# A change to a kernel

A Trainium2 kernel in Tile for eight cores. Each change is traced through the code before it is run; then its result is given, and at the end why.

## The inputs

From the reference program:

~~~python
D_MODEL = 1024
BATCH = 1
SEQ = 1024
DEPTH = 1
CTX_LEN = 256
GRID_W = 64
HEAD_DIM = 64
GQA_HEADS = 8
GQA_KV_HEADS = 2
GQA_GROUP = GQA_HEADS // GQA_KV_HEADS
DIFF_HEADS = 4
DIFF_V_DIM = 2 * HEAD_DIM
MIX_WIDTH = GQA_HEADS * HEAD_DIM + DIFF_HEADS * DIFF_V_DIM
A_Q_COLS = GQA_HEADS * HEAD_DIM
A_KV_COLS = GQA_KV_HEADS * HEAD_DIM
B_QK_COLS = DIFF_HEADS * 2 * HEAD_DIM
B_V_COLS = DIFF_HEADS * DIFF_V_DIM
QKV_COLS = A_Q_COLS + 2 * A_KV_COLS + 2 * B_QK_COLS + B_V_COLS
Q_BLOCK = 128
ROPE_THETA = 10000.0
N_EXPERTS = 32
TOP_K = 4
D_FF = D_MODEL
SWIGLU_ALPHA = 1.702
SWIGLU_LIMIT = 7.0
EXPERT_BLOCK = 128
N_MOD = 6
EPS = 1e-6
kernel_name = 'hybrid_gqa_diffattn_moe_dit_layer'
_drawn_inputs = setup_float32
def setup_float32(seed: int = 0) -> dict:
    key = jax.random.key(0)
    ks = jax.random.split(key, 21)
    f32 = jnp.float32
    nrm = lambda k, shape, s: jax.random.normal(k, shape, f32) * s
    return {
        'x': nrm(ks[0], (BATCH, SEQ, D_MODEL), 1.0),
        'c': nrm(ks[1], (BATCH, D_MODEL), 1.0),
        'ctx': nrm(ks[2], (BATCH, CTX_LEN, D_MODEL), 1.0),
        'c_ctx': nrm(ks[3], (D_MODEL,), 1.0),
        'w_ada': nrm(ks[4], (DEPTH, D_MODEL, N_MOD * D_MODEL), 0.5 * D_MODEL ** -0.5),
        'b_ada': nrm(ks[5], (DEPTH, N_MOD * D_MODEL), 0.02),
        'g_attn': 1.0 + nrm(ks[6], (DEPTH, D_MODEL), 0.05),
        'w_qkv': nrm(ks[7], (DEPTH, D_MODEL, QKV_COLS), D_MODEL ** -0.5),
        'gqa_q_norm': 1.0 + nrm(ks[8], (DEPTH, HEAD_DIM), 0.05),
        'gqa_k_norm': 1.0 + nrm(ks[9], (DEPTH, HEAD_DIM), 0.05),
        'diff_lambda': nrm(ks[10], (DEPTH, 4, HEAD_DIM), 0.1),
        'diff_subln': 1.0 + nrm(ks[11], (DEPTH, DIFF_V_DIM), 0.05),
        'w_o': nrm(ks[12], (DEPTH, MIX_WIDTH, D_MODEL), MIX_WIDTH ** -0.5),
        'g_ffn': 1.0 + nrm(ks[13], (DEPTH, D_MODEL), 0.05),
        'w_router': nrm(ks[14], (DEPTH, D_MODEL, N_EXPERTS), D_MODEL ** -0.5),
        'b_router': nrm(ks[15], (DEPTH, N_EXPERTS), 0.01),
        'w_in': nrm(ks[16], (DEPTH, N_EXPERTS, D_MODEL, 2 * D_FF), D_MODEL ** -0.5),
        'b_in': nrm(ks[17], (DEPTH, N_EXPERTS, 2 * D_FF), 0.02),
        'w_out': nrm(ks[18], (DEPTH, N_EXPERTS, D_FF, D_MODEL), D_FF ** -0.5),
        'b_out': nrm(ks[19], (DEPTH, N_EXPERTS, D_MODEL), 0.02),
        'g_final': 1.0 + nrm(ks[20], (D_MODEL,), 0.05),
    }
def setup_float32(seed=0):
    import zlib
    import numpy as np
    out = dict(_drawn_inputs(seed))
    spreads = {}
    factors = {'g_attn': 5.981,
     'gqa_q_norm': 8.0,
     'gqa_k_norm': 8.0,
     'diff_lambda': 3.655,
     'diff_subln': 3.831,
     'b_router': 21.079,
     'b_in': 23.407,
     'b_out': 29.661,
     'g_ffn': 3.292}
    for name, (base, spread) in spreads.items():
        noise = np.random.default_rng([zlib.crc32(name.encode()), seed]).standard_normal(out[name].shape)
        drawn = base * np.exp(spread * noise) if base else spread * noise
        out[name] = __import__('jax').numpy.asarray(drawn.astype(out[name].dtype))
    for name, factor in factors.items():
        out[name] = (out[name] * factor).astype(out[name].dtype)
    return out
def setup_inputs():
    return {k: jnp.asarray(v).astype(jnp.bfloat16) for k, v in setup_float32(0).items()}
~~~

## The kernel

This version passes the check below. Parts that the changes do not touch are left out, as marked.

~~~python
import math
import numpy as np
import concourse.bass as bass
from concourse import mybir
from concourse.engine_type import EngineType
F32 = mybir.dt.float32
BF = mybir.dt.bfloat16
FR = mybir.dt.float32r
F16 = mybir.dt.float16
U32 = mybir.dt.uint32
ALU = mybir.AluOpType
AF = mybir.ActivationFunctionType
AX = mybir.AxisListType
GROUPS = [list(range(8))]
EPS = 1e-6
CAP = 192
BLKS = [(0, 128), (128, 64)]
def input_shard_spec():
    ex = ("core_a", "core_b", "hbm")
    return {
        "w_in": (None, ex, None, None),
        "b_in": (None, ex, None),
        "w_out": (None, ex, None, None),
        "b_out": (None, ex, None),
    }
def _tables():
    rows = 1024 // 64
    row = np.repeat(np.arange(rows, dtype=np.float32), 64)
    col = np.tile(np.arange(64, dtype=np.float32), rows)
    inv = 10000.0 ** (-np.arange(16, dtype=np.float32) / 16)
    ang = np.stack([row[:, None] * inv, col[:, None] * inv], axis=1).astype(np.float32)
    cos, sin = np.cos(ang), np.sin(ang)
    c = np.stack([cos, cos], axis=2).reshape(1024, 64)
    s = np.stack([-sin, sin], axis=2).reshape(1024, 64)
    f = lambda a: a.reshape(8, 128, 64).transpose(1, 0, 2).reshape(128, 512)
    return np.concatenate([f(c), f(s)], axis=1).astype(np.float32)
def _consts():
    p = np.arange(128, dtype=np.float32)[:, None]
    return np.concatenate(
        [
            np.eye(128, dtype=np.float32),
            np.tile(np.arange(1, CAP + 1, dtype=np.float32)[None, :], (128, 1)),
# ... lines 43 to 45 left out
            np.tile(np.arange(8, dtype=np.float32)[None, :], (128, 1)),
# ... lines 47 to 50 left out
def kernel(tc, ins, outs):
    nc = tc.nc
    V, A, P, T, S = nc.vector, nc.scalar, nc.gpsimd, nc.tensor, nc.sync
# ... lines 54 to 60 left out
    NCST = 128 + CAP + 3 + 8 + 128
    modrow_d = nc.dram_tensor("modrow", [32, 128], F32)
    h2_d = nc.dram_tensor("h2all", [1024, 1024], BF)
    y_d = nc.dram_tensor("ypart", [1280, 1024], BF)
    with tc.sbuf_pool(name="arena", bufs=1) as ar, tc.sbuf_pool(name="sm", bufs=1) as sm, tc.sbuf_pool(
        name="wk", bufs=2
    ) as wk:
        def at(name, shape, dt, off):
            return ar.tile(shape, dt, name=name, tag=name, offset=off)
        x_sb = at("x_sb", [128, 10, 1024], BF, 0)
        xT = at("xT", [128, 8, 1280], FR, 20480)
        wx = at("wx", [128, 8, 448], FR, 61440)
        wcx = at("wcx", [128, 8, 384], FR, 75776)
        wq = at("wq", [128, 8, 448], BF, 88064)
        rows = at("rows", [128, 10, 448], F32, 95232)
        TC = at("TC", [128, 8, 2, 64], F32, 113152)
        TS = at("TS", [128, 8, 2, 64], F32, 117248)
# ... lines 78 to 82 left out
        vec = sm.tile([18, 128], BF, name="vec")
        vec2 = sm.tile([76, 128], BF, name="vec2")
        gq = sm.tile([128, 2, 64], BF, name="gq")
        idf = sm.tile([128, 128], F32, name="idf")
        xo = sm.tile([128, 1024], BF, name="xo")
        tabs = at("tabs", [128, 2, 8, 64], F32, 139776)
        cst = sm.tile([128, NCST - 128], F32, name="cst")
        dl = sm.tile([128, 4, 64], BF, name="dl")
        subg = sm.tile([128, 128], BF, name="subg")
        brt = sm.tile([128, 32], BF, name="brt")
        wrt = sm.tile([128, 8, 32], BF, name="wrt")
        idb = sm.tile([128, 128], BF, name="idb")
        idr = sm.tile([128, 128], FR, name="idr")
        idh = sm.tile([128, 128], F16, name="idh")
        trih = sm.tile([128, 128], F16, name="trih")
        onesh = sm.tile([128, 128], F16, name="onesh")
        half = sm.tile([128, 32], F32, name="half")
        zt = sm.tile([128, 1024], BF, name="zt")
        warm = sm.tile([128, 1], F32, name="warm")
        iota1 = cst[:, 0:CAP]
        pcol = cst[:, CAP : 1 + CAP]
        trash = [cst[:, 1 + CAP : 2 + CAP], cst[:, 2 + CAP : 3 + CAP]]
        jrow = cst[:, 3 + CAP : 11 + CAP]
        vcol = sm.tile([128, 76], F32, name="vcol")
        vc = sm.tile([128, 18], F32, name="vc")
        va = sm.tile([128, 10, 65], F16, name="va")
        vb = sm.tile([128, 10, 129], F16, name="vb")
        lam = sm.tile([128, 1], F32, name="lam")
        ss = sm.tile([128, 10], F32, name="ss")
        rs = sm.tile([128, 10], F32, name="rs")
        mods = sm.tile([128, 8, 5], F32, name="mods")
        m2r = sm.tile([4, 128], F32, name="m2r")
        av = sm.tile([128, 2, 8], F32, name="av")
        shh = sm.tile([128, 2, 8], F16, name="shh")
        bx = sm.tile([128, 448], F32, name="bx")
        bc = sm.tile([128, 384], F32, name="bc")
        s2 = sm.tile([128, 10, 2], F32, name="s2")
        r2 = sm.tile([128, 10, 2], F32, name="r2")
        mxp = sm.tile([128, 2, 8, 2], F32, name="mxp")
        mxb = sm.tile([128, 16 + 128], BF, name="mxb")
        m1x = sm.tile([128, 5], F32, name="m1x")
        def rsqrt(dst, src, n, scale):
            tmp = wk.tile([128, n], F32, name="rsq", tag=f"rsq{n}")
            V.tensor_scalar(tmp[:], src, scale, EPS, op0=ALU.mult, op1=ALU.add)
            P.tensor_tensor(dst, tmp[:], half[:, 0:n], ALU.pow)
# ... lines 128 to 137 left out
        def wchunk(e, kind, h):
            i = len(chunks)
            ct = at(f"wc{i}", [128, 8, 512] if kind < 2 else [128, 4, 1024], BF, 69632 + 8192 * (i % 10))
            if kind < 2:
                src = w_in[e, :, kind * 1024 + h * 512 : kind * 1024 + h * 512 + 512].rearrange("(k p) c -> p k c", p=128)
            else:
                src = w_out[e, h * 512 : h * 512 + 512, :].rearrange("(k p) c -> p k c", p=128)
            S.dma_start(out=ct[:], in_=src)
            chunks.append(ct)
            return ct
        def load_expert(e):
            d = {}
            for h in range(2):
                d[0, h] = wchunk(e, 0, h)
                d[1, h] = wchunk(e, 1, h)
            d[2, 0] = wchunk(e, 2, 0)
            d[2, 1] = wchunk(e, 2, 1)
            return d
        ORDER = {EngineType.PE, EngineType.Activation, EngineType.DVE, EngineType.SP}
        with tc.manual_schedule(engines=ORDER):
# ... lines 158 to 167 left out
            def wq_load(lo, w, src):
                return S.dma_start(out=wq[:, :, lo : lo + w], in_=wqv[:, :, bass.ds(src, w)])
            wq_load(64, 64, kv * 64 + 512)
            wq_load(192, 64, pid * 64 + 1280)
            S.dma_start(out=vec2[0:8, :], in_=ins["g_attn"][0].rearrange("(a b) -> a b", b=128))
            wq_load(256, 64, kv * 64 + 640)
            wq_load(320, 128, dh * 128 + 1792)
            V.memset(warm[:], 0.0)
            V.memset(s2[:], 1.0)
            A.activation(warm[:], warm[:], AF.Exp)
            P.memset(half[:], -0.5)
            P.memset(onesh[:], 1.0)
            for c in range(2):
                V.memset(qT[c][64:128, :].bitcast(F32), 0.0)
                P.memset(kT[c][64:128, :].bitcast(F32), 1.0)
            V.tensor_copy(idb[:], idf[:])
            V.tensor_copy(idr[:], idf[:])
            psa = tc.psum_pool(name="psa", bufs=1, reuse_waits="tile")
            pp = psa.__enter__()
            banks = dict(tp=(0, 1), mm=(2,), qkv=(3, 4), tq=(5, 6), sp=(0, 2), st=(4, 5, 6), po=(7,), a=(7,), b=(0, 1), h=(2, 3), c=(4,))
            turn = {}
            def pt_(name, shape, dt, tag):
                k = turn[tag] = turn.get(tag, -1) + 1
                bk = banks[tag]
                return pp.tile(shape, dt, name=f"{name}_{tag}{k}", tag=f"{name}_{tag}{k}", offset=2048 * bk[k % len(bk)])
            vps = pt_("vps", [128, 18], BF, "tp")
            T.transpose(vps[:], vec[:], idb[0:18, 0:18])
            V.tensor_copy(vc[:], vps[:])
            e1 = sm.tile([128, 16], F32, name="e1")
            A.activation(e1[:], vc[:, 0:16], AF.Exp, scale=-1.0)
            V.tensor_scalar(e1[:], e1[:], 1.0, None, op0=ALU.add)
            V.reciprocal(e1[:], e1[:])
            sf = sm.tile([128, 2, 8], F32, name="sf")
            V.tensor_tensor(sf[:].rearrange("p v k -> p (v k)"), vc[:, 0:16], e1[:], ALU.mult)
            sc4 = sm.tile([128, 8, 4], BF, name="sc4")
# ... lines 203 to 205 left out
            )
            mp = pt_("mp", [128, 2, 4], F32, "mm")
            for i in range(2):
                for k in range(8):
                    T.matmul(mp[:, i, :], wa1[:, k, i * 128 : i * 128 + 128], sc4[:, k, :], start=k == 0, stop=k == 7)
            m1s = sm.tile([128, 2, 4], F32, name="m1s")
            V.tensor_copy(m1s[:], mp[:])
            m1 = m1x[:, 0:4].rearrange("p (a b) -> p a b", a=2)
            V.tensor_tensor(m1, m1s[:, :, 0:2], m1s[:, :, 2:4], ALU.add)
            m1i = V.tensor_tensor(m1, m1, vc[:, 16:18].unsqueeze(2).to_broadcast([128, 2, 2]), ALU.add)
            scr = at("scr", [128, 1024], BF, 95232)
            A.activation(scr[:], xo[:], AF.Square, accum_out=m1x[:, 4:5])
# ... lines 218 to 221 left out
            tc.add_manual_dep(
# ... lines 223 to 235 left out
            S.dma_start(out=tabs[:], in_=tab[:, :].rearrange("p (a t f) -> p a t f", a=2, t=8))
            S.dma_start(out=vec2[8:12, :], in_=b_ada[bass.ds(pid * 512 + 2048, 512)].rearrange("(a b) -> a b", b=128))
            S.dma_start(out=vec2[12:76, :], in_=b_in.rearrange("e (a b) -> (e a) b", b=128))
            S.dma_start(out=wa2[:], in_=w_ada[:, bass.ds(pid * 512 + 2048, 512)].rearrange("(k p) c -> p k c", p=128))
            S.dma_start(out=cst[:], in_=cst_d[:, 128:NCST])
            S.dma_start(out=dl[:], in_=ins["diff_lambda"][0].partition_broadcast(128))
            S.dma_start(out=subg[:], in_=ins["diff_subln"][0].partition_broadcast(128))
            S.dma_start(out=brt[:], in_=ins["b_router"][0].partition_broadcast(128))
            S.dma_start(out=wrt[:], in_=ins["w_router"][0].rearrange("(k p) c -> p k c", p=128))
            P.memset(va[:, :, 64:65], 1.0)
            P.memset(vb[:, :, 128:129], 1.0)
            P.memset(mxb[:], 0.0)
            P.memset(zt[:], 0.0)
            P.tensor_copy(idh[:], idf[:])
            def xpose(t):
                tp = pt_("tp", [128, 8, 128], BF, "tp")
                for k in range(8):
                    T.transpose(tp[:, k, :], x_sb[:, t, k * 128 : k * 128 + 128], idb[:])
                (V.tensor_copy if t % 2 else A.copy)(xT[:, :, t * 128 : t * 128 + 128], tp[:])
            for t in range(2):
                xpose(t)
            for t in range(2):
                A.activation(scr[:], x_sb[:, t, :], AF.Square, accum_out=ss[:, t : t + 1])
            gps = pt_("gps", [128, 8], BF, "tp")
            T.transpose(gps[:], vec2[0:8, :], idb[0:8, 0:8])
            V.tensor_copy(vcol[:, 0:8], gps[:])
            md = sm.tile([128, 16, 2], F32, name="md")
            V.tensor_copy(md[:].rearrange("p (r i) v -> p r (i v)", i=2), mods[:, :, 0:4])
# ... lines 264 to 268 left out
            def bias(v, bt, c0):
                bp = pt_("bp", [128, 448], F32, "mm")
                for k in range(8):
                    T.matmul(
                        bp[:, 0 : 448 - c0],
                        shh[:, v, k : k + 1].to_broadcast([128, 128]),
                        wq[:, k, c0:448],
                        start=k == 0,
                        stop=k == 7,
                    )
                V.tensor_copy(bt[:], bp[:, 0 : 448 - c0]) if v else A.copy(bt[:], bp[:, 0 : 448 - c0])
            bias(1, bc, 64)
            for k in range(8):
                if k % 3 != 2:
                    A.mul(wcx[:, k, :], wq[:, k, 64:448], av[:, 1, k : k + 1])
                else:
                    V.tensor_scalar(wcx[:, k, :], wq[:, k, 64:448], av[:, 1, k : k + 1], None, op0=ALU.mult)
            bias(0, bx, 0)
            for k in range(8):
                if k < 2:
                    P.tensor_scalar(wx[:, k, :], wq[:, k, :], av[:, 0, k : k + 1], None, op0=ALU.mult)
                elif k < 5:
                    V.tensor_scalar(wx[:, k, :], wq[:, k, :], av[:, 0, k : k + 1], None, op0=ALU.mult)
                else:
                    A.mul(wx[:, k, :], wq[:, k, :], av[:, 0, k : k + 1])
            for g in range(2):
                P.tensor_tensor(
                    TC[:, :, g, :], tabs[:, 0], gq[:, g, :].unsqueeze(1).to_broadcast([128, 8, 64]), ALU.mult
                )
                for h in range(2):
                    for a in range(2):
                        lo, sw = a * 32 + h * 16, a * 32 + (1 - h) * 16
                        P.tensor_tensor(
                            TS[:, :, g, lo : lo + 16],
                            tabs[:, 1, :, lo : lo + 16],
                            gq[:, g, sw : sw + 16].unsqueeze(1).to_broadcast([128, 8, 16]),
                            ALU.mult,
                        )
            rv = rows[:].rearrange("p t (c f) -> p t c f", f=64)
            ev = [0]
            def heads_t(t0, t1, chs):
                n = t1 - t0
                for ch in chs:
                    tq = pt_("tq", [128, 512], F32, "tq")
                    for j in range(n):
                        T.matmul(tq[0:64, j * 128 : j * 128 + 128], qk[:, t0 + j, ch, :], idr[:], start=True, stop=True)
                    off = (t0 if ch % 2 else t0 - 2) * 128
                    dst = (kT if ch % 2 else qT)[ch // 2]
                    A.copy(dst[0:64, off : off + n * 128], tq[0:64, 0 : n * 128])
            def rope(t0, half_, tab_c, tab_s):
                c0 = 128 * half_
                t1_ = at(f"ropa{t0}{half_}", [128, 4, 128], F32, 12288 if half_ else (0, 4096)[t0 // 6])
                t2_ = at(f"ropb{t0}{half_}", [128, 4, 128], F32, 14336 if half_ else (2048, 6144)[t0 // 6])
                rr = rows[:, t0 : t0 + 4, c0 : c0 + 128]
                P.tensor_tensor(
# ... lines 324 to 328 left out
                if half_:
# ... lines 330 to 332 left out
                    for h in range(2):
                        for c in range(2):
                            V.tensor_tensor(o5[:, :, c, :, h, :], r5[:, :, c, :, 1 - h, :], s5[:, :, :, h, :], ALU.mult)
                else:
                    r5 = rr.rearrange("p t (b h f) -> p t b h f", h=2, f=16)
                    o5 = t2_[:].rearrange("p t (b h f) -> p t b h f", h=2, f=16)
# ... lines 339 to 347 left out
            jk = sm.tile([128, 64], F32, name="jk")
            def project(t):
                c0 = 64 if t < 2 else 0
                w = wcx if t < 2 else wx
                ps = pt_("ps", [128, 448], F32, "qkv")
                for k in range(8):
                    T.matmul(ps[:, 0 : 448 - c0], xT[:, k, t * 128 : t * 128 + 128], w[:, k, :], start=k == 0, stop=k == 7)
                V.scalar_tensor_tensor(
                    rows[:, t, c0:448],
                    ps[:, 0 : 448 - c0],
                    rs[:, t : t + 1],
                    (bc if t < 2 else bx)[:],
                    op0=ALU.mult,
                    op1=ALU.add,
# ... lines 362 to 364 left out
            def norms(t0, t1):
                rsqrt(
                    r2[:, t0:t1].rearrange("p a b -> p (a b)"),
                    s2[:, t0:t1].rearrange("p a b -> p (a b)"),
                    2 * (t1 - t0),
                    1.0 / 64,
                )
            def rope_b(t0):
                u = t0 - 2
                rope(t0, 1, tabs[:, 0, u : u + 4].unsqueeze(2).to_broadcast([128, 4, 2, 64]), tabs[:, 1, u : u + 4])
            def rope_a(t0):
                u = t0 - 2
                nv = rv[:, t0 : t0 + 4, 0:2, :]
                V.tensor_tensor(nv, nv, r2[:, t0 : t0 + 4].unsqueeze(3).to_broadcast([128, 4, 2, 64]), ALU.mult)
                rope(t0, 0, TC[:, u : u + 4], TS[:, u : u + 4])
            def values(t0, t1):
                P.tensor_copy(va[:, t0:t1, 0:64], rv[:, t0:t1, 4, :])
                A.copy(vb[:, t0:t1, 0:128], rows[:, t0:t1, 320:448])
            project(0)
            project(1)
# ... lines 385 to 400 left out
            project(4)
            vps2f = pt_("vps2f", [128, 68], F32, "mm")
            T.matmul(vps2f[:], vec2[:], idb[0:76, 8:76], start=True, stop=True)
            V.tensor_copy(vcol[:, 8:76], vps2f[:])
            mp2 = pt_("mp2", [128, 4, 2], F32, "mm")
            for i in range(4):
                for k in range(8):
                    T.matmul(mp2[:, i, :], wa2[:, k, i * 128 : i * 128 + 128], sc4[:, k, 0:4:2], start=k == 0, stop=k == 7)
            m2s = sm.tile([128, 4, 2], F32, name="m2s")
            V.tensor_copy(m2s[:], mp2[:])
            m2 = sm.tile([128, 4], F32, name="m2")
# ... lines 412 to 416 left out
            norms(2, 6)
            m2p = pt_("m2p", [4, 128], F32, "mm")
            T.transpose(m2p[:], m2[:], idf[:])
            V.tensor_copy(m2r[:], m2p[:])
# ... lines 421 to 434 left out
            send = [sm.tile([128, 8, w], F16, name=f"send{w}") for w in (64, 128)]
            recv = [sm.tile([128, 8, w], F16, name=f"recv{w}") for w in (64, 128)]
            order = [(1, 0), (1, 1), (0, 0), (0, 1)]
            pts = [at(f"pt{n}", [128, 10, 512], F16, 10240 * (n % 2)) for n in range(4)]
            def row_max(s, j):
                c, h = order[s]
                i = 4 * h + 2 * (j // 3)
                sp = pt_("sp", [128, 1024], F32, "sp")
                if j % 3 < 2:
                    q = i + j % 3
                    for n in range(2):
                        T.matmul(
                            sp[:, n * 512 : n * 512 + 512],
                            qT[c][:, q * 128 : q * 128 + 128],
                            kT[c][:, n * 512 : n * 512 + 512],
                            start=True,
                            stop=True,
                        )
                    V.tensor_reduce(mxp[:, c, q, 0:1], sp[:], axis=AX.X, op=ALU.max)
                else:
                    for n in range(2):
                        T.matmul(
                            sp[:, n * 256 : n * 256 + 256],
                            qT[c][:, (i + n) * 128 : (i + n) * 128 + 128],
                            kT[c][:, 1024:1280],
# ... lines 460 to 462 left out
                    V.tensor_reduce(
                        mxp[:, c, i : i + 2, 1],
                        sp[:, 0:512].rearrange("p (n f) -> p n f", n=2),
                        axis=AX.X,
                        op=ALU.max,
                    )
            def set_max(s):
                c, h = order[s]
                j = c * 8 + 4 * h
                V.tensor_tensor(
                    mxb[:, 64 + j : 68 + j], mxp[:, c, 4 * h : 4 * h + 4, 0], mxp[:, c, 4 * h : 4 * h + 4, 1], ALU.max
                )
                rp = pt_("rp", [128, 512], F32, "st")
                for n in range(4):
                    T.matmul(rp[:, n * 128 : n * 128 + 128], mxb[:, j + n : j + n + 128], idb[:], start=True, stop=True)
                A.mul(qT[c][64:65, h * 512 : h * 512 + 512], rp[64:65, :], -1.0)
            def weigh(s, kt):
                c, h = order[s]
                st = pt_("st", [128, 512], F32, "st")
                T.matmul(
                    st[:], kT[c][:, kt * 128 : kt * 128 + 128], qT[c][:, h * 512 : h * 512 + 512], start=True, stop=True
                )
                A.activation(pts[s][:, kt, :], st[:], AF.Exp, scale=0.125)
            def mix_v(s, i):
                c, h = order[s]
                v, dv = ((va, 64), (vb, 128))[c]
                po = pt_("po", [128, 129], F32, "po")
                for kt in range(10):
                    T.matmul(
                        po[:, 0 : dv + 1], pts[s][:, kt, i * 128 : i * 128 + 128], v[:, kt, :], start=kt == 0, stop=kt == 9
                    )
                rec = wk.tile([128, 1], F32, name="rec", tag="rec")
                V.reciprocal(rec[:], po[:, dv : dv + 1])
                V.tensor_scalar(send[c][:, 4 * h + i, :], po[:, 0:dv], rec[:], None, op0=ALU.mult)
            def exchange(c):
                with tc.collective(replica_groups=GROUPS, shared_outs=[recv[c][:]], sems=1) as cc:
                    inc = cc.remote_dma_broadcast_einops(
                        recv[c][:], send[c][:], remote_sem=cc.sems[0], rearrange="R p S f -> S p R f"
                    )
                    cc.wait_inc(cc.sems[0], inc, acquire=[recv[c][:]])
            mix = at("mix", [128, 1024], F16, 167584)
            mixT = at("mixT", [128, 8, 128], F16, 169632)
            dd = at("dd", [128, 4, 128], F32, 158368)
            sqd = at("sqd", [128, 4, 128], F32, 160416)
            s4 = sm.tile([128, 4], F32, name="s4")
            r4 = sm.tile([128, 4], F32, name="r4")
            A2 = rowb[:, 2, :]
            wrf = sm.tile([128, 8, 32], FR, name="wrf")
            def diff_mix():
                V.scalar_tensor_tensor(dd[:], recv[1][:, 1:8:2, :], lam[:], recv[1][:, 0:8:2, :], op0=ALU.mult, op1=ALU.add)
                for hh in range(4):
                    A.activation(sqd[:, hh, :], dd[:, hh, :], AF.Square, accum_out=s4[:, hh : hh + 1])
                rsqrt(r4[:], s4[:], 4, 1.0 / 128)
                V.tensor_scalar(r4[:], r4[:], 1.0 - (0.8 - 0.6 * math.exp(0.0)), None, op0=ALU.mult)
                for hh in range(4):
                    V.scalar_tensor_tensor(
                        mix[:, 512 + hh * 128 : 640 + hh * 128],
                        dd[:, hh, :],
                        r4[:, hh : hh + 1],
                        subg[:],
                        op0=ALU.mult,
                        op1=ALU.mult,
                    )
            pieces = [(s, j) for s in range(4) for j in range(6)]
            def more_max(n):
                for _ in range(n):
                    if pieces:
                        row_max(*pieces.pop(0))
# ... lines 531 to 533 left out
            values(6, 10)
            more_max(2)
            rope_a(6)
            more_max(2)
            heads_t(6, 10, (1, 0))
            S.dma_start(out=wo[:], in_=ins["w_o"][0].rearrange("(k p) c -> p k c", p=128))
            S.dma_start(
                out=rowb[:].rearrange("p a b -> p (a b)"),
                in_=modrow_d[:, :].flatten().partition_broadcast(128),
            )
            S.dma_start(out=gff[:], in_=ins["g_ffn"][0].partition_broadcast(128))
            S.dma_start(out=gfi[:], in_=ins["g_final"][:].partition_broadcast(128))
            S.dma_start(out=boutb[:], in_=b_out.partition_broadcast(128))
            S.dma_start(
                out=y_d[:, :].rearrange("(a p) d -> p a d", p=128), in_=zt[:].unsqueeze(1).to_broadcast([128, 10, 1024])
            )
            wts = [load_expert(0)]
            more_max(2)
            lp = sm.tile([128, 2, 64], F32, name="lp")
            ls = sm.tile([128, 2], F32, name="ls")
            set_max(0)
            more_max(2)
            lam_init = 0.8 - 0.6 * math.exp(0.0)
            for s in range(4):
                for kt in range(10):
                    weigh(s, kt)
                    if kt in (0, 1, 3, 4, 6, 7):
                        more_max(1)
                    if s < 3 and kt == 6:
                        set_max(s + 1)
                    if s > 0 and kt in (2, 4, 6, 8):
                        mix_v(s - 1, kt // 2 - 1)
                    if s == 0 and kt == 8:
                        V.tensor_tensor(lp[:], dl[:, 0:4:2, :], dl[:, 1:4:2, :], ALU.mult)
                        V.tensor_reduce(ls[:], lp[:], axis=AX.X, op=ALU.add)
                        A.activation(ls[:], ls[:], AF.Exp)
                        V.tensor_tensor(lam[:], ls[:, 1:2], ls[:, 0:1], ALU.subtract)
                        V.tensor_scalar(lam[:], lam[:], -lam_init, None, op0=ALU.add)
                if s == 2:
                    exchange(1)
                    V.scalar_tensor_tensor(A2, A2, 1.0, gff[:], op0=ALU.add, op1=ALU.mult)
                    P.tensor_copy(wrf[:], wrt[:])
            for i in range(4):
                mix_v(3, i)
            exchange(0)
            diff_mix()
            gtok = sm.tile([128, 8, 4], F32, name="gtok")
            h2 = at("h2", [128, 1024], FR, 154272)
            h2b = [at(f"h2b{n}", [128, 512], BF, 162464 + 1024 * n) for n in range(2)]
            h2T = at("h2T", [128, 8, 128], FR, 158368)
            pws = [pt_(f"pw{n}", [128, 512], F32, "b") for n in range(2)]
            def project_out(kk):
                mt = pt_("mt", [128, 4, 128], F16, "a")
                for k in range(4):
                    kx = 4 * kk + k
                    T.transpose(mt[:, k, :], mix[:, kx * 128 : kx * 128 + 128], idh[:])
                V.tensor_copy(mixT[:, 4 * kk : 4 * kk + 4], mt[:])
                for n in range(2):
                    for k in range(4 * kk, 4 * kk + 4):
                        T.matmul(
                            pws[n][:], mixT[:, k, :], wo[:, k, n * 512 : n * 512 + 512], start=k == 4, stop=k == 3
                        )
            project_out(1)
            A.copy(mix[:, 0:512].rearrange("p (r f) -> p r f", r=8), recv[0][:])
            project_out(0)
            s1 = sm.tile([128, 2], F32, name="s1")
            r1 = sm.tile([128, 1], F32, name="r1")
# ... lines 601 to 610 left out
            V.tensor_tensor(xa[:, 512:1024], x1[:, 512:1024], A2[:, 512:1024], ALU.mult)
            lg = pt_("lg", [128, 32], F32, "c")
            for n in range(2):
                sl = slice(n * 512, n * 512 + 512)
                V.scalar_tensor_tensor(h2[:, sl], xa[:, sl], r1[:], rowb[:, 1, sl], op0=ALU.mult, op1=ALU.add)
                A.copy(h2b[n][:], h2[:, sl].bitcast(F32))
            for n in range(2):
                ht = pt_("ht", [128, 4, 128], F32, "h")
                for k in range(4):
                    kx = 4 * n + k
                    T.matmul(ht[:, k, :], h2[:, kx * 128 : kx * 128 + 128], idr[:], start=True, stop=True)
                (V.tensor_copy if n else A.copy)(h2T[:, 4 * n : 4 * n + 4], ht[:])
                for k in range(4 * n, 4 * n + 4):
                    T.matmul(lg[:], h2T[:, k, :], wrf[:, k, :], start=k == 0, stop=k == 7)
            def gather_h(n):
                sl = slice(n * 512, n * 512 + 512)
                with tc.collective(replica_groups=GROUPS, shared_outs=[h2_d[:, sl]], sems=1) as cc:
                    inc = cc.remote_dma_broadcast_einops(
                        h2_d[:, sl], h2b[n][:], remote_sem=cc.sems[0], repeat="R p f -> S (R p) f"
                    )
                    cc.wait_inc(cc.sems[0], inc, acquire=[h2_d[:, sl]])
            gather_h(0)
            lgs = sm.tile([128, 32], F32, name="lgs")
            V.tensor_tensor(lgs[:], lg[:], brt[:], ALU.add)
            m8 = sm.tile([128, 8], F32, name="m8")
            V.max(m8[:], lgs[:])
            ngm = sm.tile([128, 1], F32, name="ngm")
            V.tensor_scalar(ngm[:], m8[:, 0:1], -1.0, None, op0=ALU.mult)
            ex = sm.tile([128, 32], F32, name="ex")
            A.activation(ex[:], lgs[:], AF.Exp, bias=ngm[:])
            gsum = sm.tile([128, 1], F32, name="gsum")
            V.scalar_tensor_tensor(ex[:], lgs[:], m8[:, 3:4], ex[:], op0=ALU.is_ge, op1=ALU.mult, accum_out=gsum[:])
            V.reciprocal(gsum[:], gsum[:])
            V.tensor_scalar(ex[:], ex[:], gsum[:], None, op0=ALU.mult)
            with tc.collective(replica_groups=GROUPS, shared_outs=[gtok[:]], sems=1) as cc:
                inc = cc.remote_dma_broadcast_einops(
                    gtok[:], ex[:], remote_sem=cc.sems[0], rearrange="R p (S e) -> S p R e", sizes=dict(e=4)
                )
                cc.wait_inc(cc.sems[0], inc, acquire=[gtok[:]])
            gather_h(1)
            psa.__exit__(None, None, None)
            ptok = sm.tile([128, 8, 4], F32, name="ptok")
            mskh = sm.tile([128, 8, 4], F16, name="mskh")
            meta = sm.tile([128, 8, 4, 3], F16, name="meta")
            P.tensor_copy(trih[:], cst[:, 11 + CAP : 139 + CAP])
            P.tensor_copy(meta[:, :, :, 0], pcol.unsqueeze(2).to_broadcast([128, 8, 4]))
            P.tensor_copy(meta[:, :, :, 1], jrow.unsqueeze(2).to_broadcast([128, 8, 4]))
            with tc.psum_pool(name="ps4", bufs=1, reuse_waits="tile") as pp:
                V.tensor_scalar(mskh[:], gtok[:], 0.0, None, op0=ALU.is_gt)
                V.tensor_copy(meta[:, :, :, 2], gtok[:])
                cp = pp.tile([128, 8, 4], F32, name="cp")
                T.matmul(cp[:], trih[:], mskh[:], start=True, stop=False)
                for j in range(7):
                    T.matmul(
                        cp[:, j + 1 : 8, :],
                        onesh[:],
                        mskh[:, j : j + 1, :].to_broadcast([128, 7 - j, 4]),
                        start=False,
                        stop=j == 6,
                    )
                V.tensor_tensor(ptok[:], cp[:], mskh[:], ALU.mult)
        wts += [load_expert(e) for e in range(1, 4)]
        with tc.psum_pool(name="ps5", bufs=2, reuse_waits="tile") as pp, tc.psum_pool(
            name="ps5b", bufs=3, reuse_waits="tile"
        ) as pf:
            nslot = [0]
            def ew(name, shape, dt, off):
                nslot[0] += 1
                return at(f"{name}_{nslot[0]}", shape, dt, off)
            def dispatch(e):
                b = e % 2
                base = 154272 if b else 0
                sh = ew("S", [128, 8, CAP], F16, base)
                V.tensor_tensor(
                    sh[:],
                    iota1.unsqueeze(1).to_broadcast([128, 8, CAP]),
                    ptok[:, :, e : e + 1].to_broadcast([128, 8, CAP]),
                    ALU.is_equal,
                )
                r = []
                for bi, (b0, bn) in enumerate(BLKS):
                    mpp = pp.tile([128, 3], F32, name="mpp", tag="mpp")
                    for j in range(8):
                        T.matmul(mpp[0:bn, :], sh[:, j, b0 : b0 + bn], meta[:, j, e, :], start=j == 0, stop=j == 7)
                    ms = wk.tile([128, 3], F32, name="ms", tag=f"ms{bi}")
                    V.tensor_copy(ms[0:bn], mpp[0:bn])
                    idf_ = wk.tile([128, 2], F32, name="idx_f", tag=f"idxf{bi}")
                    V.scalar_tensor_tensor(
                        idf_[0:bn, 0:1], ms[0:bn, 1:2], 128.0, ms[0:bn, 0:1], op0=ALU.mult, op1=ALU.add
                    )
                    ig = wk.tile([128, 1], U32, name="ig", tag=f"ig{bi}")
                    V.tensor_scalar(ig[0:bn], idf_[0:bn, 0:1], -1.0, 0.0, op0=ALU.add, op1=ALU.max)
                    xg = ew("xg", [128, 1024], BF, base + 3072 + 2048 * bi)
                    P.indirect_dma_start(
                        out=xg[0:bn, :],
                        out_offset=None,
                        in_=h2_d[:, :],
                        in_offset=bass.IndirectOffsetOnAxis(ap=ig[0:bn, 0:1], axis=0),
                    )
                    V.scalar_tensor_tensor(
                        idf_[0:bn, 1:2], ms[0:bn, 0:1], 0.0, trash[bi][0:bn], op0=ALU.is_equal, op1=ALU.mult
                    )
                    isx = wk.tile([128, 1], U32, name="isx", tag=f"isx{bi}")
                    V.scalar_tensor_tensor(
                        isx[0:bn], idf_[0:bn, 0:1], -1.0, idf_[0:bn, 1:2], op0=ALU.add, op1=ALU.add
                    )
                    r.append((ms, isx, xg))
                return base, r
            def ffn(e, wt, disp):
                base, r = disp
                xgT = ew("xgT", [128, 8, CAP], BF, base + 7168)
                for kk in range(2):
                    tpx = pp.tile([128, 4, CAP], BF, name="tpx", tag="tpx")
                    for k in range(4):
                        for bi, (b0, bn) in enumerate(BLKS):
                            kx = kk * 4 + k
                            T.transpose(tpx[:, k, b0 : b0 + bn], r[bi][2][0:bn, kx * 128 : kx * 128 + 128], idb[0:bn, 0:bn])
                    (A.copy if kk else V.tensor_copy)(xgT[:, kk * 4 : kk * 4 + 4, :], tpx[:])
                act = ew("act", [128, 8, CAP], BF, base + 10240)
                for f in range(8):
                    h, fo = f // 4, (f % 4) * 128
                    hp = pf.tile([128, 2, CAP], F32, name="hp", tag="hp")
# ... lines 733 to 737 left out
                    xgl = wk.tile([128, CAP], F32, name="xgl")
# ... lines 739 to 741 left out
                    xl = wk.tile([128, CAP], F32, name="xl")
                    V.tensor_scalar(xl[:], hp[:, 1, :], bl1[:, e * 8 + f : e * 8 + f + 1], 8.0, op0=ALU.add, op1=ALU.min)
                    th = wk.tile([128, CAP], F32, name="th")
                    A.activation(th[:], xgl[:], AF.Tanh, scale=0.851)
                    tt = wk.tile([128, CAP], F32, name="tt")
                    V.scalar_tensor_tensor(tt[:], th[:], 1.0, xgl[:], op0=ALU.add, op1=ALU.mult)
                    V.scalar_tensor_tensor(act[:, f, :], xl[:], -6.0, tt[:], op0=ALU.max, op1=ALU.mult)
                for bi, (b0, bn) in enumerate(BLKS):
# ... lines 750 to 752 left out
                    for n in range(2):
                        sl = slice(n * 512, n * 512 + 512)
                        yp = pp.tile([128, 512], F32, name="yp", tag="mpp")
# ... lines 756 to 761 left out
                        )
                        A.mul(yb[0:bn, sl], ys[0:bn, sl], ms[0:bn, 2:3])
                    P.indirect_dma_start(
                        out=y_d[:, :],
                        out_offset=bass.IndirectOffsetOnAxis(ap=isx[0:bn, 0:1], axis=0),
                        in_=yb[0:bn, :],
                        in_offset=None,
                        compute_op=ALU.add,
                    )
            bl1 = sm.tile([128, 32], F32, name="bl1")
            V.tensor_scalar(
                bl1[:].rearrange("p (e f) -> p e f", e=4),
                vcol[:, 12:76].rearrange("p (e g f) -> p e g f", e=4, g=2)[:, :, 1, :],
                1.0,
                None,
                op0=ALU.add,
            )
            disp = dispatch(0)
            for e in range(4):
                nxt = dispatch(e + 1) if e < 3 else None
                ffn(e, wts[e], disp)
                disp = nxt
        sq9 = at("sq9", [128, 1024], F32, 0)
        s9 = sm.tile([128, 2], F32, name="s9")
        with tc.psum_pool(name="ps6", bufs=2, reuse_waits="tile") as pp:
            yrs = [at(f"yr{n}", [128, 8, 512], BF, 20480 + 8192 * n) for n in range(2)]
            with tc.collective(replica_groups=GROUPS, shared_outs=[y[:] for y in yrs], sems=2) as cc:
                incs = [
                    cc.remote_dma_broadcast_einops(
                        yrs[n][:],
                        y_d[0:1024, n * 512 : n * 512 + 512],
                        remote_sem=cc.sems[n],
                        rearrange="R (S p) f -> S p R f",
                        sizes=dict(p=128),
                    )
                    for n in range(2)
# ... lines 798 to 800 left out
            for n in range(2):
                sl = slice(n * 512, n * 512 + 512)
                yf = pp.tile([128, 512], F32, name="yf", tag="yf")
# ... lines 804 to 810 left out
            r9 = sm.tile([128, 1], F32, name="r9")
# ... lines 812 to 828 left out
~~~

## The check

Each version is built for the chip and then run in the instruction-level simulator with its race detector on. The run must end, and the outputs must be finite and agree with the reference within bounds. A version can fail by a data race, a semaphore race, a deadlock, NaN or inf, wrong values, a read of memory that it has not written, or a refusal by the build. The simulator fills memory that was never written with NaN and refuses most reads of bytes that still belong to an earlier tile. Tile gives a tile its slot at its first write; tiles of one tag take their slots in the order in which the code first writes them, while other ready work may be reordered; a deadlock over slots is found when the kernel is built.

## Change 1, to the kernel above

~~~diff
--- before.py
+++ after.py
@@ -184,7 +184,7 @@
             V.tensor_copy(idr[:], idf[:])
             psa = tc.psum_pool(name="psa", bufs=1, reuse_waits="tile")
             pp = psa.__enter__()
-            banks = dict(tp=(0, 1), mm=(2,), qkv=(3, 4), tq=(5, 6), sp=(0, 2), st=(4, 5, 6), po=(7,), a=(7,), b=(0, 1), h=(2, 3), c=(4,))
+            banks = dict(tp=(0, 1), mm=(2, 7), qkv=(3, 4), tq=(5, 6), sp=(0, 2), st=(4, 5, 6), po=(7,), pe=(0, 1, 2, 3), a=(7,), b=(0, 1), h=(2, 3), c=(4,))
             turn = {}
             def pt_(name, shape, dt, tag):
                 k = turn[tag] = turn.get(tag, -1) + 1
@@ -242,6 +242,9 @@
             S.dma_start(out=subg[:], in_=ins["diff_subln"][0].partition_broadcast(128))
             S.dma_start(out=brt[:], in_=ins["b_router"][0].partition_broadcast(128))
             S.dma_start(out=wrt[:], in_=ins["w_router"][0].rearrange("(k p) c -> p k c", p=128))
+            S.dma_start(
+                out=y_d[:, :].rearrange("(a p) d -> p a d", p=128), in_=zt[:].unsqueeze(1).to_broadcast([128, 10, 1024])
+            )
             P.memset(va[:, :, 64:65], 1.0)
             P.memset(vb[:, :, 128:129], 1.0)
             P.memset(mxb[:], 0.0)
@@ -251,7 +254,7 @@
                 tp = pt_("tp", [128, 8, 128], BF, "tp")
                 for k in range(8):
                     T.transpose(tp[:, k, :], x_sb[:, t, k * 128 : k * 128 + 128], idb[:])
-                (V.tensor_copy if t % 2 else A.copy)(xT[:, :, t * 128 : t * 128 + 128], tp[:])
+                (V.tensor_copy if t in (1, 4, 8) else A.copy)(xT[:, :, t * 128 : t * 128 + 128], tp[:])
             for t in range(2):
                 xpose(t)
             for t in range(2):
@@ -483,17 +486,27 @@
                     st[:], kT[c][:, kt * 128 : kt * 128 + 128], qT[c][:, h * 512 : h * 512 + 512], start=True, stop=True
                 )
                 A.activation(pts[s][:, kt, :], st[:], AF.Exp, scale=0.125)
+            late = []
+            pos = []
             def mix_v(s, i):
                 c, h = order[s]
                 v, dv = ((va, 64), (vb, 128))[c]
-                po = pt_("po", [128, 129], F32, "po")
+                if s == 3:
+                    po = pt_("po", [128, 129], F32, "pe")
+                else:
+                    if not pos:
+                        pos.append(pt_("po", [128, 3, 129], F32, "po"))
+                    po = pos[0][:, (4 * s + i) % 3, :]
                 for kt in range(10):
                     T.matmul(
                         po[:, 0 : dv + 1], pts[s][:, kt, i * 128 : i * 128 + 128], v[:, kt, :], start=kt == 0, stop=kt == 9
                     )
                 rec = wk.tile([128, 1], F32, name="rec", tag="rec")
                 V.reciprocal(rec[:], po[:, dv : dv + 1])
-                V.tensor_scalar(send[c][:, 4 * h + i, :], po[:, 0:dv], rec[:], None, op0=ALU.mult)
+                late.append((send[c][:, 4 * h + i, :], po[:, 0:dv], rec[:]))
+            def scale_out():
+                while late:
+                    A.mul(*late.pop(0))
             def exchange(c):
                 with tc.collective(replica_groups=GROUPS, shared_outs=[recv[c][:]], sems=1) as cc:
                     inc = cc.remote_dma_broadcast_einops(
@@ -508,12 +521,13 @@
             r4 = sm.tile([128, 4], F32, name="r4")
             A2 = rowb[:, 2, :]
             wrf = sm.tile([128, 8, 32], FR, name="wrf")
-            def diff_mix():
+            def diff_stats():
                 V.scalar_tensor_tensor(dd[:], recv[1][:, 1:8:2, :], lam[:], recv[1][:, 0:8:2, :], op0=ALU.mult, op1=ALU.add)
                 for hh in range(4):
                     A.activation(sqd[:, hh, :], dd[:, hh, :], AF.Square, accum_out=s4[:, hh : hh + 1])
                 rsqrt(r4[:], s4[:], 4, 1.0 / 128)
-                V.tensor_scalar(r4[:], r4[:], 1.0 - (0.8 - 0.6 * math.exp(0.0)), None, op0=ALU.mult)
+            def diff_mix():
+                V.tensor_scalar(r4[:], r4[:], 1.0 - lam_init, None, op0=ALU.mult)
                 for hh in range(4):
                     V.scalar_tensor_tensor(
                         mix[:, 512 + hh * 128 : 640 + hh * 128],
@@ -544,39 +558,40 @@
             S.dma_start(out=gff[:], in_=ins["g_ffn"][0].partition_broadcast(128))
             S.dma_start(out=gfi[:], in_=ins["g_final"][:].partition_broadcast(128))
             S.dma_start(out=boutb[:], in_=b_out.partition_broadcast(128))
-            S.dma_start(
-                out=y_d[:, :].rearrange("(a p) d -> p a d", p=128), in_=zt[:].unsqueeze(1).to_broadcast([128, 10, 1024])
-            )
             wts = [load_expert(0)]
             more_max(2)
             lp = sm.tile([128, 2, 64], F32, name="lp")
             ls = sm.tile([128, 2], F32, name="ls")
             set_max(0)
-            more_max(2)
             lam_init = 0.8 - 0.6 * math.exp(0.0)
             for s in range(4):
                 for kt in range(10):
                     weigh(s, kt)
-                    if kt in (0, 1, 3, 4, 6, 7):
+                    if s == 0 or kt in (0, 2, 3, 5, 7, 8):
                         more_max(1)
-                    if s < 3 and kt == 6:
+                    if (s, kt) in ((0, 8), (1, 5), (2, 5)):
                         set_max(s + 1)
+                    if kt in (3, 5, 7, 9):
+                        scale_out()
                     if s > 0 and kt in (2, 4, 6, 8):
                         mix_v(s - 1, kt // 2 - 1)
-                    if s == 0 and kt == 8:
+                    if s == 1 and kt == 8:
                         V.tensor_tensor(lp[:], dl[:, 0:4:2, :], dl[:, 1:4:2, :], ALU.mult)
                         V.tensor_reduce(ls[:], lp[:], axis=AX.X, op=ALU.add)
                         A.activation(ls[:], ls[:], AF.Exp)
                         V.tensor_tensor(lam[:], ls[:, 1:2], ls[:, 0:1], ALU.subtract)
                         V.tensor_scalar(lam[:], lam[:], -lam_init, None, op0=ALU.add)
+                    if (s, kt) == (3, 6):
+                        diff_stats()
                 if s == 2:
                     exchange(1)
                     V.scalar_tensor_tensor(A2, A2, 1.0, gff[:], op0=ALU.add, op1=ALU.mult)
                     P.tensor_copy(wrf[:], wrt[:])
+            diff_mix()
             for i in range(4):
                 mix_v(3, i)
+                scale_out()
             exchange(0)
-            diff_mix()
             gtok = sm.tile([128, 8, 4], F32, name="gtok")
             h2 = at("h2", [128, 1024], FR, 154272)
             h2b = [at(f"h2b{n}", [128, 512], BF, 162464 + 1024 * n) for n in range(2)]
@@ -619,9 +634,9 @@
                 for k in range(4):
                     kx = 4 * n + k
                     T.matmul(ht[:, k, :], h2[:, kx * 128 : kx * 128 + 128], idr[:], start=True, stop=True)
-                (V.tensor_copy if n else A.copy)(h2T[:, 4 * n : 4 * n + 4], ht[:])
-                for k in range(4 * n, 4 * n + 4):
-                    T.matmul(lg[:], h2T[:, k, :], wrf[:, k, :], start=k == 0, stop=k == 7)
+                V.tensor_copy(h2T[:, 4 * n : 4 * n + 4], ht[:])
+            for k in range(8):
+                T.matmul(lg[:], h2T[:, k, :], wrf[:, k, :], start=k == 0, stop=k == 7)
             def gather_h(n):
                 sl = slice(n * 512, n * 512 + 512)
                 with tc.collective(replica_groups=GROUPS, shared_outs=[h2_d[:, sl]], sems=1) as cc:
@@ -650,6 +665,8 @@
             gather_h(1)
             psa.__exit__(None, None, None)
             ptok = sm.tile([128, 8, 4], F32, name="ptok")
+            iota_h = sm.tile([128, CAP], F16, name="iota_h")
+            P.tensor_copy(iota_h[:], iota1)
             mskh = sm.tile([128, 8, 4], F16, name="mskh")
             meta = sm.tile([128, 8, 4, 3], F16, name="meta")
             P.tensor_copy(trih[:], cst[:, 11 + CAP : 139 + CAP])
@@ -681,12 +698,8 @@
                 b = e % 2
                 base = 154272 if b else 0
                 sh = ew("S", [128, 8, CAP], F16, base)
-                V.tensor_tensor(
-                    sh[:],
-                    iota1.unsqueeze(1).to_broadcast([128, 8, CAP]),
-                    ptok[:, :, e : e + 1].to_broadcast([128, 8, CAP]),
-                    ALU.is_equal,
-                )
+                for j in range(8):
+                    V.tensor_scalar(sh[:, j, :], iota_h[:], ptok[:, j, e : e + 1], None, op0=ALU.is_equal)
                 r = []
                 for bi, (b0, bn) in enumerate(BLKS):
                     mpp = pp.tile([128, 3], F32, name="mpp", tag="mpp")
~~~

### Trace

1. The hunks, in order.
 - `banks`: `mm` alternates 2 and 7; a new tag `pe` uses 0 to 3.
 - The `S.dma_start` that fills `y_d` from `zt` moves up, to just after the `wrt` load.
 - `xpose`: tiles 1, 4, 8 go to VectorE, the others to ScalarE.
 - `mix_v`: one shared `po` tile `[128, 3, 129]` for s below 3, `pe` tiles for s = 3; the scaling is queued in `late` and issued by `scale_out` as `A.mul`.
 - `diff_mix` splits into `diff_stats` and `diff_mix`.
 - The old place of the `y_d` fill is removed, one `more_max(2)` goes, and the loop's `kt` conditions change.
 - `h2T` copies both go to VectorE; the `lg` matmuls form one loop of 8.
 - `iota_h` (F16, 384 bytes) is added; `sh` comes from eight `V.tensor_scalar`.

2. Banks of `mm`. `k % 2` gives bank 2, then 7. Pool tiles at one offset follow one another, and `po` first uses bank 7 in the weigh loop, after the printed `mm` users `mp`, `bp`, `vps2f`, `mp2`, `m2p`. Could a tile of one bank be overwritten while live? Each is copied out by a V or A instruction written right after its matmuls, such as `V.tensor_copy(m1s[:], mp[:])`, before the next user of that bank. That closes it.

3. The moved fill. The new order of the text is: `wrt` load, then `S.dma_start(out=y_d..., in_=zt[:].unsqueeze(1)...)`, then `P.memset(va...)`, `P.memset(vb...)`, `P.memset(mxb...)`, and only then `P.memset(zt[:], 0.0)`. Who writes `zt` before the DMA reads it? The tile is made by `zt = sm.tile([128, 1024], BF, name="zt")`, which writes nothing, and the only printed write is that memset. In the old version the fill stood after `boutb`, far behind the memset, so the read followed the write.

4. Could the dependency tracker still put the memset first? Dependencies come from the access history in the order of the code. The DMA reads `zt` when no write has been recorded, so it has no read-after-write edge; the later memset gets a write-after-read edge on the DMA instead. That edge orders the two the wrong way round. SP is in `ORDER`, so the DMA also keeps its early place in its queue. The memset is on GpSimd, outside `ORDER`, but the edge holds it back. The DMA therefore reads 128 partitions of 2048 bytes that hold no written data. Lines before it are partly left out (158 to 167, 218 to 235); a second writer of `zt` there would make the printed memset superfluous, and none is shown.

5. What would follow from that read? The memory holds the NaN fill, and it would go to all 1280 rows of `y_d`. The later `compute_op=ALU.add` scatter would add onto NaN, and `yrs` would carry it to the output. The read itself comes first. Whether Tile already objects to a read of a tile without a first write at build time is not settled by the printed lines.

6. The shared `po` tile. It is 3 × 129 × 4 = 1548 bytes, under one 2048-byte bank. With s = 1, i = 0..3 the index `(4 * s + i) % 3` gives 1, 2, 0, 1; with s = 2 it gives 2, 0, 1, 2. Does `start` on one third destroy another? As the Trainium skill states on the PSUM page, `first_mm` clears bits and not data over the bank, and the earlier group has already ended with `kt == 9`, so its values remain for the read. Only a group still open would be harmed, and none is: TensorE runs one group after another.

7. PE writing one third of bank 7 while ScalarE or VectorE reads another third would collide, by the same page. Tile's bank tracker serializes pairs of engines on one bank within a tensor, and `pos[0]` is one tensor, so that is closed.

8. `late` and `rec`. `mix_v` comes at kt 2, 4, 6, 8 and `scale_out` at 3, 5, 7, 9, so at most one entry waits, and `rec` has two slots. In the tail each `mix_v(3, i)` is followed by `scale_out()`. `send[1]` is complete at (2, 9), before `exchange(1)`; `send[0]` before `exchange(0)`. `A.mul` with a `[128, 1]` scale is the form already used with `av`. No fault there.

9. Counts of `pieces`, 24 in all. The printed calls before `set_max(0)` give 2 + 2 + 2 = 6, enough for s = 0 (lines 531 to 533 are left out and could only add). Then s = 0 pops one at every kt: 15 by kt 8, and `set_max(1)` needs 12. By the end of s = 0 there are 16; (1, 5) has added kt 0, 2, 3, 5, giving 20 against 18 for `set_max(2)`. At (2, 5) all 24 are gone. Every maximum exists before it is read.

10. The `pe` tiles in banks 0 to 3. The `sp` tiles at banks 0 and 2 span two banks each and were last reduced in s = 2 at the latest; `pws` in banks 0 and 1 is written after the `pe` readers. The order closes both.

11. `diff_stats` at (3, 6): `recv[1]` is acquired in `exchange(1)` after s = 2, and `lam` is finished at (1, 8). `lam_init` is bound before the loop, so both calls find it. `s4`, `r4`, `dd` are written before `diff_mix`. Closed.

12. `lg` in one loop has `start` at k = 0 and `stop` at 7, with both `h2T` halves written before. `iota_h` copies integers 1 to 192, exact in F16; it is written before `dispatch`, and the F32 `ptok` scalar is one value per partition. Legal and equal to the old compare.

13. Weighing. Everything except the moved fill closes. The `zt` read stands ahead of its only printed write and is the same on every schedule, because the recorded edge runs from the read to the memset. The forecast is a read of never-written SBUF by the `y_d` fill, met before any NaN could reach an output; a refusal by the build is the less likely form, and NaN the next.

Verdict before the run: it reads memory that it has not written, or goes out of bounds (chance of passing: 4 in 100).

### Result

The version read memory that it had not written, or went out of bounds.

~~~text
concourse.bass_interp.WorkerFailure: Worker process crashed during simulation: 2 (exit code 1), 3 (exit code 1), 4 (exit code 1), 5 (exit code 1), 7 (exit code 1), 8 (exit code 1)
Worker 2 raised RuntimeError: Attempt to read data for sbuf tensor zt_135 (id: 38) accessed memory that's uninitialized
(The other workers' errors are in this exception's `raised`, and on stderr.)
~~~

## Trying a fix

Steps 3 and 4 hold: the message's `zt_135` on worker 2 is the tile `zt`, which the moved `y_d` fill reads before `P.memset(zt[:], 0.0)`. A repair must write `zt` ahead of the fill. Moving the memset keeps the fill early, as the change wants.

~~~diff
--- before.py
+++ after.py
@@ -243,4 +243,5 @@
             S.dma_start(out=brt[:], in_=ins["b_router"][0].partition_broadcast(128))
             S.dma_start(out=wrt[:], in_=ins["w_router"][0].rearrange("(k p) c -> p k c", p=128))
+            P.memset(zt[:], 0.0)
             S.dma_start(
                 out=y_d[:, :].rearrange("(a p) d -> p a d", p=128), in_=zt[:].unsqueeze(1).to_broadcast([128, 10, 1024])
@@ -249,5 +250,4 @@
             P.memset(vb[:, :, 128:129], 1.0)
             P.memset(mxb[:], 0.0)
-            P.memset(zt[:], 0.0)
             P.tensor_copy(idh[:], idf[:])
             def xpose(t):
~~~

The memset is now recorded first, so the fill gets a read-after-write edge and SP waits for GpSimd. The memset needs no input, so no cycle arises, and no space is added. A second fault may have been hidden: `dd` and `sqd` are now written at (3, 6), while `qT[0]` and `kT[0]`, whose offsets are not printed, are still read. The rest of the change traces clean, so a pass is likelier than not. Chance of passing: 80 in 100.

The patched version passed the check.

The pass confirms that `zt` is written before the fill reads it, and the suspected second fault at (3, 6) did not show; nothing was run on a chip. The patch cures the fault and keeps the fill early. The fill, and SP work queued behind it, now waits for the memset. The memset could also stand beside `P.memset(half[:], -0.5)`. No run tested the other hunks alone.

## Why change 1 failed

The deciding rule is Tile's. It derives dependencies from the access history in code order, so a read traced before any write has no writer to wait for.

In the kernel before the change the fill stood after the `boutb` load, well behind the memset, and that position protected it.

The result on a chip could be wrong too (not run). `y_d` is the base for the scatter with `compute_op=ALU.add`, and the Trainium skill's DMA page says that an accumulate reads its destination. Whatever `zt` held would be added into the result.

The trace in hindsight. The forecast was right. Steps 3 and 4 decided it and hold. Step 11's "both calls find it" is loose, since of the two functions only `diff_mix` reads `lam_init`. Recounted from the printed calls: 1548 bytes for the shared `po` tile, 15 pieces gone at (0, 8), 20 at (1, 5), 24 at (2, 5). Step 4's doubt about a second writer in left-out lines is settled by the message, and the pass of the patched version bears this out. Step 5's doubt is settled as well: the program was built, and the simulator raised the error. The NaN path into `yrs` in step 5 was not reached.

To carry over. When an instruction that reads a tile is moved earlier in a Tile kernel, check that the write it needs still stands before it in the code, because a read traced before its write gets no edge to wait on.
